# A change to a kernel

A Trainium2 kernel in raw Bass. Each change is traced through the code before it is run; then its result is given, and at the end why.

## The inputs

From the reference program:

~~~python
D_MODEL = 1024
BATCH = 1
SEQ = 512
DEPTH = 1
HEAD_DIM = 64
FOX_HEADS = 8
SWA_Q_HEADS = 8
SWA_KV_HEADS = 2
SWA_GROUP = SWA_Q_HEADS // SWA_KV_HEADS
WINDOW = 128
Q_BLOCK = 128
D_FF = 2816
ROPE_THETA = 10000.0
RMS_EPS = 1e-6
FOX_WIDTH = FOX_HEADS * HEAD_DIM
SWA_Q_WIDTH = SWA_Q_HEADS * HEAD_DIM
SWA_KV_WIDTH = SWA_KV_HEADS * HEAD_DIM
IN_SPLIT_SIZES = (FOX_WIDTH, FOX_WIDTH, FOX_WIDTH, FOX_HEADS, SWA_Q_WIDTH, SWA_KV_WIDTH, SWA_KV_WIDTH, D_MODEL, D_MODEL)
IN_COLS = sum(IN_SPLIT_SIZES)
kernel_name = "hybrid_fox_swa_sink_macaron"
_drawn_inputs = setup_inputs
def setup_inputs(seed: int = 0) -> dict:
    key = jax.random.key(seed)
    ks = jax.random.split(key, 20)
    f32 = jnp.float32
    def dense(k, fan_in, fan_out):
        return jax.random.normal(k, (DEPTH, fan_in, fan_out), f32) * fan_in ** -0.5
    def gain(k):
        return 1.0 + 0.05 * jax.random.normal(k, (DEPTH, D_MODEL), f32)
    return {
        "x": jax.random.normal(ks[0], (BATCH, SEQ, D_MODEL), f32),
        "ffn1_pre_g": gain(ks[1]),
        "ffn1_post_g": gain(ks[2]),
        "ffn1_w_gate": dense(ks[3], D_MODEL, D_FF),
        "ffn1_w_up": dense(ks[4], D_MODEL, D_FF),
        "ffn1_w_down": dense(ks[5], D_FF, D_MODEL),
        "mix_pre_g": gain(ks[6]),
        "mix_post_g": gain(ks[7]),
        "w_in": dense(ks[8], D_MODEL, IN_COLS),
        "fox_forget_bias": 1.0 + 3.0 * jax.random.uniform(ks[9], (DEPTH, FOX_HEADS), f32),
        "swa_sinks": 0.5 * jax.random.normal(ks[10], (DEPTH, SWA_Q_HEADS), f32),
        "w_branch_fox": dense(ks[11], FOX_WIDTH, D_MODEL),
        "w_branch_swa": dense(ks[12], SWA_Q_WIDTH, D_MODEL),
        "w_out": dense(ks[13], D_MODEL, D_MODEL),
        "ffn2_pre_g": gain(ks[14]),
        "ffn2_post_g": gain(ks[15]),
        "ffn2_w_gate": dense(ks[16], D_MODEL, D_FF),
        "ffn2_w_up": dense(ks[17], D_MODEL, D_FF),
        "ffn2_w_down": dense(ks[18], D_FF, D_MODEL),
    }
def setup_inputs(seed=0):
    import zlib
    import numpy as np
    out = dict(_drawn_inputs(seed))
    spreads = {}
    factors = {'swa_sinks': 8.0, 'ffn2_post_g': 3.62}
    for name, (base, spread) in spreads.items():
        noise = np.random.default_rng([zlib.crc32(name.encode()), seed]).standard_normal(out[name].shape)
        drawn = base * np.exp(spread * noise) if base else spread * noise
        out[name] = __import__('jax').numpy.asarray(drawn.astype(out[name].dtype))
    for name, factor in factors.items():
        out[name] = (out[name] * factor).astype(out[name].dtype)
    return out
~~~

## The kernel

This version passes the check below. Parts that the changes do not touch are left out, as marked.

~~~python
from contextlib import ExitStack
import numpy as np
import concourse.bass as bass
from concourse import mybir
F32 = mybir.dt.float32
F32R = mybir.dt.float32r
ACT = mybir.ActivationFunctionType
ALU = mybir.AluOpType
AX = mybir.AxisListType
P = 128
D = 1024
S = 512
F = 2816
DH = 64
HEADS = 8
KD = D // P
KF = F // P
TB = S // P
EPS = 1e-6
SCALE = DH ** -0.5
MASKED = -(2.0 ** 126)
DVE_TILES = 6
RING = 4
UNIT = 8 * P
DOWN_PARTS = (6, 5, 6, 5)
DOWN_FROM = (0, 6, 11, 17)
X_PARTS = ((0,), (1,), (2, 3), (4, 5), (6, 7))
# ... lines 28 to 34 stand in the diff
MIX_UNITS = OUT + KD
# ... lines 36 to 41 stand in the diff
            return ctx.enter_context(nc.sbuf_tensor(name, shape, dt))
        def sem(name):
            return ctx.enter_context(nc.semaphore(name))
        xs_hi = sb("xs_hi", [P, KD, S], F32R)
        xs_lo_at = -(-nc.sbuf_base // 32) * 32
        xs_lo = sb("xs_lo", [P, KD, S], F32R)
        h_hi = sb("h_hi", [P, KF, S], F32R)
        h_lo = sb("h_lo", [P, KF, S], F32R)
# ... lines 50 to 54 left out
        cum_r = sb("cum_r", [P, S], F32R)
        x = sb("x", [P, KD, S])
        raw = sb("raw", [P, RING, UNIT])
        tmp = sb("tmp", [P, 4, S])
        gate_b = sb("gate_b", [P, KD, S])
        rsb = sb("rsb", [P, S])
# ... lines 61 to 67 left out
        rs = sb("rs", [P, TB])
# ... lines 69 to 73 left out
        y = nc.alloc_sbuf_tensor_at("y", [P, KD, S], F32, offset=xs_lo_at)
        ps = ctx.enter_context(nc.psum_tensor("ps", [P, 8, S], F32))
# ... lines 76 to 79 left out
        v_hi = h_hi[:, T_V:T_V + 5, :].rearrange("p a b -> p (a b)").rearrange("p (t c) -> p t c", t=TB)
        v_lo = h_lo[:, T_V:T_V + 5, :].rearrange("p a b -> p (a b)").rearrange("p (t c) -> p t c", t=TB)
        pt_hi, pt_lo = h_hi[:, T_PT:T_PT + 4, :], h_lo[:, T_PT:T_PT + 4, :]
# ... lines 83 to 87 left out
        w_lo_made = sem("w_lo_made")
        w_used = sem("w_used")
# ... lines 90 to 95 left out
        pre = [{n: sem(f"pre{i}_{n}") for n in ("hi", "lo", "sq", "acc", "ss", "ms", "rs", "diag", "bc", "rsb")}
               for i in range(3)]
        post = [{n: sem(f"post{i}_{n}") for n in ("sq", "acc", "ss", "ms", "rs", "diag", "bc", "t", "x")}
                for i in range(3)]
        ffn = [{n: sem(f"ffn{i}_{n}") for n in ("scaled", "silu", "prod", "hi", "lo", "evac")} for i in range(2)]
        proj_evac = sem("proj_evac")
# ... lines 102 to 104 left out
        v_hi_made = sem("v_hi_made")
        rope_scaled = sem("rope_scaled")
        rope_parts = sem("rope_parts")
        fgate = sem("fgate")
        fgate_act = sem("fgate_act")
        fox = {n: sem(f"fox_{n}") for n in ("score", "max", "exp", "rec", "norm", "tr", "pth", "ptl", "pv", "oh", "ol")}
        swa = {n: sem(f"swa_{n}") for n in ("score", "rawmax", "max", "exp", "sum", "rec", "norm", "tr", "pth", "ptl",
                                            "pv", "oh")}
        mix_evac = sem("mix_evac")
# ... lines 114 to 129 left out
        def _(sp):
            def load(u0, i, src, elems):
                if not (isinstance(i, int) and u0 + RING * i < RING):
                    sp.wait_ge(w_lo_made, RING * i + (u0 - RING + 1))
# ... lines 134 to 186 left out
        def _(pe):
            def product(o, st, mv, first=False, last=False):
                nc.tensor.matmul(o, st[0], mv[0], start=first, stop=False, skip_group_check=True)
                nc.tensor.matmul(o, st[0], mv[1], start=False, stop=False, skip_group_check=True)
                return nc.tensor.matmul(o, st[1], mv[0], start=False, stop=last, skip_group_check=True)
            def wblock(u0, k, width=P):
                s = u0 % RING
                return w_hi[:, s, k * width:(k + 1) * width], w_lo[:, s, k * width:(k + 1) * width]
            def xtile(k, a=0, b=S):
                return xs_hi[:, k, a:b], xs_lo[:, k, a:b]
            def htile(k, a=0, b=S):
                return h_hi[:, k, a:b], h_lo[:, k, a:b]
# ... lines 199 to 214 left out
            def broadcast_factor(n, bank):
                pe.wait_ge(n["diag"], 1)
                nc.tensor.matmul(ps[:, bank, :], ones[:, :], tmp[:, 3, :], start=True, stop=True).then_inc(n["bc"], 1)
            def first_group(base, n, width):
                for k in range(KD // 2):
                    pe.wait_ge(n["lo"], k + 1)
                    for j in range(width):
                        if k == 0:
                            pe.wait_ge(w_lo_made, base + j + 1)
                        product(ps[:, j, :], wblock(base + j, k), xtile(k), first=(k == 0))
                for j in range(width):
# ... lines 226 to 229 left out
                    last.then_inc(w_used, 1)
            def project(u0, i, bank):
                pe.wait_ge(w_lo_made, RING * i + (u0 + 1))
                for k in range(KD):
                    last = product(ps[:, bank, :], wblock(u0, k), xtile(k), first=(k == 0), last=(k == KD - 1))
                last.then_inc(w_used, 1)
# ... lines 236 to 240 left out
            def run_ffn(base, f, npre, npost):
# ... lines 242 to 260 left out
                with pe.Fori(0, KD // 2) as i:
                    for j in range(2):
                        pe.wait_ge(f["evac"], 2 * i + (KF - 1 + j))
                        for c in range(4):
                            u0 = base + GATE_UP_UNITS + 4 * j + c
                            pe.wait_ge(w_lo_made, 8 * i + (u0 + 1))
# ... lines 267 to 270 left out
                            last.then_inc(w_used, 1)
                post_norm(npost)
            def gate_half(v, half):
                u0 = MIX + GATES + v
                if half == 0:
                    pe.wait_ge(w_lo_made, u0 + 1)
                    if v:
                        pe.wait_ge(gate_evac, v)
                for k in range(4 * half, 4 * half + 4):
                    last = product(ps[:, 7, :], wblock(u0, k), xtile(k), first=(k == 0), last=(k == KD - 1))
                if half:
                    last.then_inc(w_used, 1)
            def fox_masks(h):
                for b in range(TB):
                    if h:
                        pe.wait_ge(fox["exp"], 4 * (h - 1) + b + 1)
                    nc.tensor.matmul(ps[:, b, b * P:(b + 1) * P], ident_r[:, :], mask_r[:, 1, :],
                                     start=True, stop=False, skip_group_check=True)
            def fox_scores(h, blocks):
                r = DH * (h % 2)
                q, k = T_QA + h // 2, T_KA + h // 2
                for b in blocks:
# ... lines 293 to 296 left out
                    product(o, (h_hi[r:r + DH, q, b * P:n], h_lo[r:r + DH, q, b * P:n]),
                            (h_hi[r:r + DH, k, 0:n], h_lo[r:r + DH, k, 0:n]), last=True).then_inc(fox["score"], 1)
            def fox_transpose(h, blocks):
                for b in blocks:
                    pe.wait_ge(fox["norm"], 4 * h + b + 1)
                    if 4 * h + b >= 2:
                        pe.wait_ge(fox["ptl"], 4 * h + b - 1)
# ... lines 304 to 306 left out
                    last.then_inc(fox["tr"], 1)
            def fox_values(h):
                pe.wait_ge(fox["ptl"], 4 * (h + 1))
                if h:
                    pe.wait_ge(fox["ol"], h)
                c = P * (h // 2)
                for j in range(TB):
                    last = product(ps[:, 6, j * P:S], (v_hi[:, j, c:c + P], v_lo[:, j, c:c + P]),
                                   (pt_hi[:, j, j * P:S], pt_lo[:, j, j * P:S]), first=(j == 0), last=(j == TB - 1))
                last.then_inc(fox["pv"], 1)
            def swa_scores(h):
                r = DH * (h % 2)
                q = T_QB + h // 2
                if h == 0:
                    pe.wait_ge(fox["exp"], 4 * HEADS)
                elif h >= 2:
# ... lines 323 to 334 left out
                for b in range(TB):
                    k0, k1 = max(0, b - 1) * P, (b + 1) * P
                    last = product(place(b)[:, 2 * P - (k1 - k0):2 * P],
                                   (h_hi[r:r + DH, q, b * P:k1], h_lo[r:r + DH, q, b * P:k1]),
                                   (h_hi[r:r + DH, T_KB, k0:k1], h_lo[r:r + DH, T_KB, k0:k1]), last=True)
                last.then_inc(swa["score"], 1)
            def swa_transpose(h):
                pe.wait_ge(swa["norm"], h + 1)
                if h == 0:
                    pe.wait_ge(fox["ptl"], 4 * HEADS)
# ... lines 345 to 353 left out
            def swa_values(h):
                pe.wait_ge(swa["ptl"], 2 * (h + 1))
                if h == 0:
                    pe.wait_ge(fox["ol"], HEADS)
                else:
                    pe.wait_ge(mix_evac, h)
                c = P * (HEADS // 2)
                for j in range(TB):
                    n = min(2 * P, S - j * P)
                    last = product(ps[:, 6, j * P:j * P + n], (v_hi[:, j, c:c + P], v_lo[:, j, c:c + P]),
# ... lines 364 to 369 stand in the diff
                sum_squares(npre)
                project(MIX + K_A, 0, 4)
                broadcast_factor(npre, 7)
                project(MIX + K_A + 1, 0, 5)
                for t in (2, 3):
# ... lines 375 to 394 stand in the diff
                    for k in range(KD):
# ... lines 396 to 409 stand in the diff
                        fox_masks(h + 1)
                        fox_scores(h + 1, (0, 1))
                        fox_transpose(h, (2,))
                        fox_scores(h + 1, (2,))
                        fox_transpose(h, (3,))
                        fox_scores(h + 1, (3,))
# ... lines 416 to 449 stand in the diff
                        u0 = MIX + OUT + j
                        pe.wait_ge(w_lo_made, 4 * i + (u0 + 1))
                        pe.wait_ge(merged_lo, KD - 1)
                        for k in range(KD):
                            if k == KD - 1:
                                pe.wait_ge(merged_lo, KD)
                            last = product(ps[:, j % 2, :], wblock(u0, k), htile(T_MERGED + k),
                                           first=(k == 0), last=(k == KD - 1))
                        last.then_inc(w_used, 1)
# ... lines 459 to 464 left out
        def _(act):
            def split_hi(u0, i=0, elems=UNIT):
                s, n = loads_of(u0)
                act.wait_ge(w_loaded[s], 16 * i + n)
                if not (isinstance(i, int) and u0 + RING * i < RING):
                    act.wait_ge(w_used, RING * i + (u0 - RING + 1))
                nc.scalar.activation(w_hi[:, s, 0:elems], raw[:, s, 0:elems], ACT.Copy).then_inc(w_hi_made, 1)
            def copy_factor(n):
                act.wait_ge(n["bc"], 1)
                nc.scalar.activation(rsb[:, :], ps[:, 7, :], ACT.Copy).then_inc(n["rsb"], 1)
            def high_input(k, n, g):
                nc.scalar.activation(xs_hi[:, k, :], x[:, k, :], ACT.Copy, scale=gain[:, g, k:k + 1]).then_inc(n["hi"], 1)
# ... lines 477 to 480 left out
            def result_tile(d0, i, bank, n, g, used, evac, unit=None, at=0, elems=UNIT):
                d = i + d0
                act.wait_ge(w_used, used)
                act.wait_ge(n["acc"], d + 1)
                nc.scalar.activation(sq[:, d0 % 2, :], ps[:, bank, :], ACT.Square).then_inc(n["sq"], 1)
                if unit is not None:
                    split_hi(unit, at, elems)
                nc.scalar.activation(y[:, bass.ds(d, 1), :].rearrange("p a b -> p (a b)"), ps[:, bank, :], ACT.Copy,
                                     scale=gain[:, g, bass.ds(d, 1)]).then_inc(evac, 1)
# ... lines 490 to 494 left out
            def run_ffn(base, f, npre, npost, gpost, nnext, gnext, next_base):
                for j in range(4):
                    split_hi(base + 4 + j)
                copy_factor(npre)
                def activate(t, i=0):
# ... lines 500 to 502 left out
                    nc.scalar.activation(h_hi[:, bass.ds(i + t, 1), :].rearrange("p a b -> p (a b)"), tmp[:, 2, :],
                                         ACT.Copy).then_inc(f["hi"], 1)
                activate(0)
                activate(1)
                def tile(t, i):
                    for j in range(2):
                        split_hi(base + 2 * t + 4 + j, i)
                    activate(t, 2 * i)
                with act.Fori(0, (KF - 4) // 2) as i:
                    tile(2, i)
                    tile(3, i)
                for t in (KF - 2, KF - 1):
                    for j in range(2):
                        c = 2 * (t - KF + 2) + j
                        split_hi(base + GATE_UP_UNITS + c, 0, DOWN_PARTS[c] * P)
                    activate(t)
                def down(d0, i, sizes, u0):
                    used = 4 * i + (base + GATE_UP_UNITS + 4 * d0 + 4)
                    for c in range(3):
                        split_hi(u0 + c, i, sizes[c] * P)
                    result_tile(d0, i, d0 % 2, npost, gpost, used, f["evac"], u0 + 3, i, sizes[3] * P)
                u0 = base + GATE_UP_UNITS + 4
                with act.Fori(0, (KD - 2) // 2) as i:
# ... lines 526 to 534 left out
            def high_part(n, dst):
                if n < 8:
                    act.wait_ge(proj_evac, n + 1)
                else:
                    act.wait_ge(proj_val, n - 7)
                nc.scalar.activation(dst, tmp[:, 2 + n % 2, :], ACT.Copy).then_inc(proj_hi, 1)
            def fox_exp(h, blocks):
                for b in blocks:
                    act.wait_ge(fox["max"], 4 * h + b + 1)
                    if h:
                        act.wait_ge(fox["tr"], 4 * (h - 1) + b + 1)
                    n = (b + 1) * P
                    nc.scalar.activation(tmp[:, b, 0:n], ps[:, b, 0:n], ACT.Exp, bias=negmax[:, 0, b:b + 1],
                                         accum_out=rowsum[:, 0, b:b + 1]).then_inc(fox["exp"], 1)
            def swa_exp(h):
# ... lines 550 to 552 left out
                if h == 0:
                    act.wait_ge(fox["tr"], 4 * HEADS)
                elif h >= 2:
# ... lines 556 to 561 left out
            def run_mixer():
                for j in range(4):
                    split_hi(MIX + 4 + j)
                copy_factor(pre[1])
                for t in range(4):
                    high_part(t, h_hi[:, T_QA + t, :])
                for t in range(4):
                    split_hi(MIX + K_A + t + 4)
                    high_part(4 + t, h_hi[:, T_KA + t, :])
                split_hi(MIX + FG + 4)
                act.wait_ge(fgate, 3)
                nc.scalar.activation(tmp[0:HEADS, 1, :], tmp[0:HEADS, 1, :], ACT.Exp).then_inc(fgate_act, 1)
                act.wait_ge(fgate_act, 1)
                nc.scalar.activation(tmp[0:HEADS, 1, :], tmp[0:HEADS, 1, :], ACT.Ln, bias=1.0).then_inc(fgate_act, 1)
                act.wait_ge(fgate, 4)
# ... lines 577 to 592 stand in the diff
                                         scale=rs[:, t:t + 1]).then_inc(v_hi_made, 1)
                def fox_high(h, blocks):
                    for b in blocks:
                        act.wait_ge(fox["tr"], 4 * h + b + 1)
                        if b == 0 and h:
                            act.wait_ge(fox["pv"], h)
# ... lines 599 to 604 stand in the diff
                        fox_high(h, (0, 1))
                        fox_exp(h + 1, (0, 1))
                        fox_high(h, (2,))
                        fox_exp(h + 1, (2,))
                        fox_high(h, (3,))
                        fox_exp(h + 1, (3,))
# ... lines 611 to 617 stand in the diff
                                         ACT.Copy).then_inc(fox["oh"], 1)
                for h in range(HEADS):
                    for g, n in ((0, 512), (1, 384)):
                        act.wait_ge(swa["tr"], 2 * h + g + 1)
                        if g == 0 and h >= 2:
                            act.wait_ge(swa["pv"], h - 1)
                        if g == 0 and h < 2:
                            act.wait_ge(fox["pv"], HEADS)
                        nc.scalar.activation(ptb_hi[:, h % 2, 512 * g:512 * g + n], ps[:, 4 + g, 0:n],
# ... lines 627 to 638 stand in the diff
                        at = bass.ds(4 * i + j, 1)
                        for g in (x, gate_b):
                            v = g[:, at, :].rearrange("p a b -> p (a b)")
                            last = nc.scalar.activation(v, v, ACT.Sigmoid)
                        last.then_inc(gate_sig, 1)
                        split_hi(MIX + BRANCH + j + 4, i)
                        act.wait_ge(merged_val, 4 * i + (j + 1))
                        nc.scalar.activation(
                            h_hi[:, bass.ds(4 * i + (T_MERGED + j), 1), :].rearrange("p a b -> p (a b)"),
                            tmp[:, 2, :], ACT.Copy).then_inc(merged_hi, 1)
                with act.Fori(0, KD // 4) as i:
                    for j in range(4):
                        u0 = MIX + OUT + j
                        result_tile(j, 4 * i, j % 2, post[1], 3, 4 * i + (u0 + 1), mix_evac, u0 + 4, i)
                next_input(post[1], pre[2], 4)
            act.wait_ge(fills_made, 1)
            nc.scalar.activation(half[:, :], ones[:, 0:TB], ACT.Copy, scale=-0.5).then_inc(half_made, 1)
            act.wait_ge(gain_loaded, 16)
            for j, part in enumerate(X_PARTS):
# ... lines 658 to 660 left out
                if j == 0:
                    split_hi(FFN1)
                    split_hi(FFN1 + 1)
                for k in part:
                    square_input(k, pre[0])
            split_hi(FFN1 + 2)
            split_hi(FFN1 + 3)
            act.wait_ge(small_loaded, 64)
            nc.scalar.activation(ident_r[:, :], cst[:, 0:P], ACT.Copy)
            nc.scalar.activation(pick_r[:, :], cst[:, 4 * P:4 * P + HEADS], ACT.Copy)
            nc.scalar.activation(mask_r[:, :, :], cst[:, P:4 * P].rearrange("p (a b) -> p a b", a=3),
                                 ACT.Copy).then_inc(consts_split, 1)
# ... lines 673 to 676 left out
            nc.scalar.activation(rsb[:, :], ps[:, 7, :], ACT.Copy).then_inc(last_factor, 1)
        @block.vector
        def _(dve):
            def split_lo(u0, i=0, elems=UNIT):
                s = u0 % RING
                dve.wait_ge(w_hi_made, RING * i + (u0 + 1))
                nc.vector.tensor_tensor(w_lo[:, s, 0:elems], raw[:, s, 0:elems], w_hi[:, s, 0:elems].bitcast(F32),
                                        ALU.subtract).then_inc(w_lo_made, 1)
# ... lines 685 to 688 left out
            def mean_squares(n, bank, c):
                dve.wait_ge(n["ss"], 1)
                nc.vector.tensor_scalar(ms[:, :], ps[:, bank, 0:TB], c ** -2 / D, c ** -2 * EPS,
                                        ALU.mult, ALU.add).then_inc(n["ms"], 1)
            def diagonal(n):
                dve.wait_ge(n["rs"], 1)
                nc.vector.tensor_tensor(tmp[:, 3, :].rearrange("p (t q) -> p t q", t=TB),
                                        ident.unsqueeze(1).to_broadcast([P, TB, P]),
                                        rs[:, :].unsqueeze(2).to_broadcast([P, TB, P]), ALU.mult).then_inc(n["diag"], 1)
            def residual(n, evac, evacs, nnext, g, tiles):
                def scale(k):
# ... lines 700 to 707 left out
                scale(0)
                add(0)
                scale(1)
# ... lines 711 to 720 left out
            def run_ffn(base, f, npre, npost, nnext, gnext, next_base):
                nc.vector.memset(acc_post, 0.0).then_inc(npost["acc"], 1)
                for j in range(4):
                    split_lo(base + 4 + j)
# ... lines 725 to 727 left out
                def evacuate(t, i, bank):
                    dve.wait_ge(w_used, 2 * i + (base + 2 * t + 2))
                    nc.vector.tensor_tensor(tmp[:, 0, :], ps[:, bank, :], rsb[:, :], ALU.mult).then_inc(f["scaled"], 1)
                    nc.vector.tensor_tensor(tmp[:, 1, :], ps[:, bank + 1, :], rsb[:, :], ALU.mult).then_inc(f["evac"], 1)
# ... lines 732 to 735 left out
                    nc.vector.tensor_tensor(h_lo[:, bass.ds(i + t, 1), :].rearrange("p a b -> p (a b)"), tmp[:, 2, :],
                                            h_hi[:, bass.ds(i + t, 1), :].rearrange("p a b -> p (a b)").bitcast(F32),
# ... lines 738 to 740 left out
                def tile(t, i, bank):
                    for j in range(2):
                        split_lo(base + 2 * t + 4 + j, i)
                    evacuate(t, 2 * i, bank)
                tile(2, 0, 4)
                tile(3, 0, 2)
                with dve.Fori(0, (KF - 6) // 2) as i:
                    tile(4, i, 0)
                    tile(5, i, 2)
                for t in (KF - 2, KF - 1):
                    for j in range(2):
                        c = 2 * (t - KF + 2) + j
                        split_lo(base + GATE_UP_UNITS + c, 0, DOWN_PARTS[c] * P)
# ... lines 754 to 759 left out
                def down(d0, i, sizes, u0):
                    for c in range(3):
                        split_lo(u0 + c, i, sizes[c] * P)
                    add_tile(d0, i)
                    split_lo(u0 + 3, i, sizes[3] * P)
                u0 = base + GATE_UP_UNITS + 4
                with dve.Fori(0, (KD - 2) // 2) as i:
# ... lines 767 to 769 left out
                if nnext is not None:
                    for c in range(RING - 1):
                        split_lo(next_base + c)
                mean_squares(npost, 2, 0.5)
                if nnext is not None:
                    split_lo(next_base + RING - 1)
                diagonal(npost)
                residual(npost, f["evac"], KF + KD, nnext, gnext, KD if nnext is not None else DVE_TILES)
            def scaled_tile(n, bank, scale, u):
                dve.wait_ge(w_used, MIX + u + 1)
                nc.vector.scalar_tensor_tensor(tmp[:, 2 + n % 2, :], ps[:, bank, :], scale, rsb[:, :], ALU.mult,
                                               ALU.mult).then_inc(proj_evac, 1)
            def low_part(n, dst_hi, dst_lo):
                dve.wait_ge(proj_hi, n + 1)
                nc.vector.tensor_tensor(dst_lo, tmp[:, 2 + n % 2, :], dst_hi.bitcast(F32), ALU.subtract).then_inc(proj_lo, 1)
            def roped_tile(n, bank, scale, u):
                dve.wait_ge(w_used, MIX + u + 1)
                nc.vector.scalar_tensor_tensor(tmp[:, 0, :], ps[:, bank, :], scale, cos, ALU.mult, ALU.mult)
                for a in range(4):
                    r, o = 32 * a, 32 * (a ^ 1)
# ... lines 790 to 796 stand in the diff
                    dve.wait_ge(fox["score"], 4 * h + b + 1)
                    nc.vector.tensor_reduce(negmax[:, 0, b:b + 1], ps[:, b, 0:(b + 1) * P], AX.X, ALU.max,
                                            negate=True).then_inc(fox["max"], 1)
            def fox_recip(h, blocks):
                for b in blocks:
                    dve.wait_ge(fox["exp"], 4 * h + b + 1)
                    nc.vector.reciprocal(recip[:, 0, b:b + 1], rowsum[:, 0, b:b + 1]).then_inc(fox["rec"], 1)
# ... lines 804 to 818 left out
            def run_mixer():
                npre = pre[1]
                for j in range(4):
                    split_lo(MIX + 4 + j)
# ... lines 823 to 825 left out
                for n in range(4):
                    scaled_tile(n, n, SCALE, Q_A + n)
                    low_part(n, h_hi[:, T_QA + n, :], h_lo[:, T_QA + n, :])
                nc.vector.tensor_tensor(cos, cos, rsb[:, :], ALU.mult)
                nc.vector.tensor_tensor(sin, sin, rsb[:, :], ALU.mult).then_inc(rope_scaled, 1)
                for t in range(4):
                    n = 4 + t
                    split_lo(MIX + K_A + t + 4)
                    scaled_tile(n, (4, 5, 0, 1)[t], 1.0, K_A + t)
                    low_part(n, h_hi[:, T_KA + t, :], h_lo[:, T_KA + t, :])
                split_lo(MIX + FG + 4)
                dve.wait_ge(w_used, MIX + FG + 1)
                z, a, zero = tmp[0:HEADS, 0, :], tmp[0:HEADS, 1, :], tmp[0:HEADS, 2, :]
                nc.vector.memset(zero, 0.0)
                nc.vector.tensor_tensor(z, ps[0:HEADS, 6, :], rsb[0:HEADS, :], ALU.mult).then_inc(proj_evac, 1)
                dve.wait_ge(proj_evac, 9)
                nc.vector.tensor_scalar(z, z, fbias[:, 0:1], None, ALU.add).then_inc(fgate, 2)
                dve.wait_ge(fgate, 2)
                nc.vector.scalar_tensor_tensor(a, z, -1.0, z, ALU.mult, ALU.min).then_inc(fgate, 1)
                dve.wait_ge(fgate_act, 2)
                nc.vector.scalar_tensor_tensor(a, z, 0.0, a, ALU.min, ALU.subtract).then_inc(rope_parts, 1)
                dve.wait_ge(rope_parts, 1)
                nc.vector.tensor_tensor_scan(z, a, zero, 0.0, ALU.add, ALU.add).then_inc(fgate, 1)
                dve.wait_ge(fgate_act, 4)
                for r in (0, DH):
# ... lines 851 to 871 stand in the diff
                    last = nc.vector.scalar_tensor_tensor(v_lo[:, t, S:S + P], ps[:, 3, t * P:(t + 1) * P],
                                                          rs[:, t:t + 1], v_hi[:, t, S:S + P].bitcast(F32),
                                                          ALU.mult, ALU.subtract)
                last.then_inc(proj_evac, 1)
                def fox_low(h, blocks):
                    for b in blocks:
                        dve.wait_ge(fox["pth"], 4 * h + b + 1)
                        nc.vector.tensor_tensor(pt_lo[:, 0:b + 1, b * P:(b + 1) * P],
                                                ps[:, 4 + b % 2, 0:(b + 1) * P].rearrange("p (j q) -> p j q", q=P),
                                                pt_hi[:, 0:b + 1, b * P:(b + 1) * P].bitcast(F32),
                                                ALU.subtract).then_inc(fox["ptl"], 1)
                def gate_out(v):
                    dve.wait_ge(w_used, MIX + GATES + v + 1)
# ... lines 885 to 894 stand in the diff
                        fox_recip(h + 1, (0, 1))
                        fox_low(h, (2,))
                        fox_max(h + 1, (2,))
                        fox_low(h, (3,))
                        fox_max(h + 1, (3,))
                        fox_recip(h + 1, (2, 3))
                    else:
# ... lines 902 to 916 stand in the diff
                        nc.vector.tensor_tensor(ptb_lo[:, h % 2, 512 * g:512 * g + n], ps[:, 4 + g, 0:n],
                                                ptb_hi[:, h % 2, 512 * g:512 * g + n].bitcast(F32),
# ... lines 919 to 932 stand in the diff
                        dve.wait_ge(w_used, 4 * i + (MIX + BRANCH + j + 1))
                        dve.wait_ge(gate_sig, 4 * i + (j + 1))
                        at = bass.ds(4 * i + j, 1)
                        nc.vector.tensor_tensor(tmp[:, 0, :], ps[:, b, :], x[:, at, :].rearrange("p a b -> p (a b)"),
                                                ALU.mult).then_inc(branch_parts, 1)
                        nc.vector.tensor_tensor(tmp[:, 1, :], ps[:, b + 1, :],
                                                gate_b[:, at, :].rearrange("p a b -> p (a b)"),
                                                ALU.mult).then_inc(mix_evac, 1)
                        dve.wait_ge(mix_evac, 4 * i + (HEADS + j + 1))
                        nc.vector.tensor_tensor(tmp[:, 2, :], tmp[:, 0, :], tmp[:, 1, :], ALU.add).then_inc(merged_val, 1)
                        split_lo(MIX + BRANCH + j + 4, i)
                        dve.wait_ge(merged_hi, 4 * i + (j + 1))
                        at = bass.ds(4 * i + (T_MERGED + j), 1)
                        nc.vector.tensor_tensor(h_lo[:, at, :].rearrange("p a b -> p (a b)"), tmp[:, 2, :],
                                                h_hi[:, at, :].rearrange("p a b -> p (a b)").bitcast(F32),
                                                ALU.subtract).then_inc(merged_lo, 1)
                nc.vector.memset(acc_post, 0.0).then_inc(post[1]["acc"], 1)
                for j in range(KD):
                    if j < KD - 1:
# ... lines 952 to 954 left out
                        split_lo(MIX + OUT + j + 4)
                mean_squares(post[1], 2, 1.0)
                split_lo(FFN2 + RING - 1)
                diagonal(post[1])
                residual(post[1], mix_evac, HEADS + 2 * KD, pre[2], 4, KD)
            nc.vector.memset(ones[:, :], 1.0).then_inc(fills_made, 1)
            nc.vector.memset(cum_r[:, :].bitcast(F32), 0.0).then_inc(fills_made, 1)
            for k in range(KD):
                low_input(k, pre[0], 0)
                if k == 0:
                    split_lo(FFN1)
                    split_lo(FFN1 + 1)
            split_lo(FFN1 + 2)
            split_lo(FFN1 + 3)
# ... lines 969 to 974 left out
        def _(pool):
# ... lines 976 to 988 left out
            def power(n):
                pool.wait_ge(n["ms"], 1)
                nc.gpsimd.tensor_tensor(rs[:, :], ms[:, :], half[:, :], ALU.pow).then_inc(n["rs"], 1)
# ... lines 992 to 997 left out
            for h in range(HEADS):
                for b in range(TB):
                    pool.wait_ge(fox["rec"], 4 * h + b + 1)
                    n = (b + 1) * P
                    nc.gpsimd.tensor_scalar(tmp[:, b, 0:n], tmp[:, b, 0:n], recip[:, 0, b:b + 1], None,
                                            ALU.mult).then_inc(fox["norm"], 1)
# ... lines 1004 to 1013 left out
def tiles(w, rows):
    return w.reshape(rows, P, -1, P).transpose(2, 1, 0, 3).reshape(-1, P, rows * P)
def kernel(**inputs):
    import concourse.bacc as _bacc
    from concourse.bass_utils import run_bass_kernel_spmd as _run
    a = {k: np.asarray(v) for k, v in inputs.items()}
    def gate_up(n):
        g, u = tiles(a[f"ffn{n}_w_gate"][0], KD), tiles(a[f"ffn{n}_w_up"][0], KD)
        return np.ascontiguousarray(np.stack([g, u], axis=1).reshape(-1, P, UNIT))
    w_in = a["w_in"][0]
    fox = HEADS * DH
    cuts = np.cumsum([0, fox, fox, fox, HEADS, fox, P, P, D, D])
    q_a, k_a, v_a, f_a, q_b, k_b, v_b, gate_a, gate_b = (w_in[:, s:e] for s, e in zip(cuts[:-1], cuts[1:]))
    order = np.arange(HEADS).reshape(2, HEADS // 2).T.reshape(-1)
    q_b = q_b.reshape(D, HEADS, DH)[:, order].reshape(D, fox)
    w_swa = a["w_branch_swa"][0].reshape(HEADS, DH, D)[order].reshape(fox, D)
    f_wide = w_in[:, cuts[3]:cuts[3] + P]
# ... lines 1031 to 1038 stand in the diff
    i = np.arange(P)
    before = np.where(i[None, :] > i[:, None], 0.0, MASKED)
    same = np.where(i[None, :] <= i[:, None], 0.0, MASKED)
    pick = ((i[:, None] % 32 == np.arange(HEADS)[None, :]) & (i[:, None] % DH < 40)).astype(np.float32)
    consts = np.concatenate([np.eye(P), before, same, np.full((P, P), MASKED), pick], axis=1).astype(np.float32)
    inv = (np.float32(1.0) / np.float32(10000.0) ** (np.arange(0, DH, 2, dtype=np.float32) / np.float32(DH)))
    ang = (np.arange(S, dtype=np.float32)[:, None] * inv.astype(np.float32)[None, :]).T
    cos, sin = np.cos(ang), np.sin(ang)
    rope = np.stack([np.tile(cos, (4, 1)), np.tile(np.concatenate([sin, -sin]), (2, 1))], axis=1).astype(np.float32)
    arrays = {
        "x_in": a["x"][0].T.reshape(KD, P, S).transpose(1, 0, 2),
        "gu1": gate_up(1), "dn1": tiles(a["ffn1_w_down"][0], KF), "mixw": mixw,
        "gu2": gate_up(2), "dn2": tiles(a["ffn2_w_down"][0], KF), "gains": gains, "sinks": sinks,
        "forget_bias": a["fox_forget_bias"][0].reshape(HEADS, 1), "consts": consts, "rope": rope,
    }
    arrays = {k: np.ascontiguousarray(v) for k, v in arrays.items()}
    nc = _bacc.Bacc("TRN2", target_bir_lowering=False, num_devices=1, dynamic_dma_scratch_size=1024)
    args = [nc.dram_tensor(k, v.shape, F32, kind="ExternalInput").ap() for k, v in arrays.items()]
    x_kept = nc.dram_tensor("x_kept", (P, KD, S), F32).ap()
    out = nc.dram_tensor("out", (P, KD, S), F32, kind="ExternalOutput").ap()
    build(nc, *args, x_kept, out)
    r = _run(nc, [arrays], core_ids=[0])
    got = np.asarray(r.results[0]["out"])
    return np.ascontiguousarray(got.transpose(1, 0, 2).reshape(D, S).T)[None]
~~~

## The check

Each version is built for the chip and then run in the instruction-level simulator with its race detector on. The run must end, and the outputs must be finite and agree with the reference within bounds. A version can fail by a data race, a semaphore race, a deadlock, NaN or inf, wrong values, a read of memory that it has not written, or a refusal by the build. The simulator fills memory that was never written with NaN and refuses most reads of bytes that still belong to an earlier tile.

## Change 1, to the kernel above

~~~diff
--- before.py
+++ after.py
@@ -28,7 +28,7 @@
 GATE_UP_UNITS = 2 * KF
 DOWN_UNITS = 4 * KD
 FFN_UNITS = GATE_UP_UNITS + DOWN_UNITS
-Q_A, K_A, FG, V_A, Q_B, K_B, V_B = 0, 4, 8, 9, 13, 17, 18
+Q_A, K_A, FG, Q_B, K_B, V_A, V_B = 0, 4, 8, 9, 13, 14, 18
 GATES = 19
 BRANCH = GATES + 2 * KD
 OUT = BRANCH + KD
@@ -36,6 +36,7 @@
 FFN1, MIX, FFN2 = 0, FFN_UNITS, FFN_UNITS + MIX_UNITS
 T_QA, T_QB, T_KA, T_KB, T_V, T_PT = 0, 4, 8, 12, 13, 18
 T_MERGED = 8
+V_BANKS = (4, 5, 6, 2)
 def build(nc, x_in, gu1, dn1, mixw, gu2, dn2, gains, sinks, forget_bias, consts, rope, x_kept, out):
     with ExitStack() as ctx:
         def sb(name, shape, dt=F32):
@@ -364,6 +365,20 @@
                                    (ptb_hi[:, h % 2, 256 * j:256 * j + n], ptb_lo[:, h % 2, 256 * j:256 * j + n]),
                                    first=(j == 0), last=(j == TB - 1))
                 last.then_inc(swa["pv"], 1)
+            def branch_a(d):
+                pe.wait_ge(w_lo_made, MIX + BRANCH + d + 1)
+                if d == 0:
+                    pe.wait_ge(fox["ol"], HEADS)
+                for k in range(4):
+                    product(ps[:, 2 * (d % 2), :], wblock(MIX + BRANCH + d, k), htile(T_QA + k),
+                            first=(k == 0), last=(k == 3))
+            def branch_b(d):
+                for k in range(4):
+                    if d == 0 and k == 3:
+                        pe.wait_ge(mix_evac, HEADS)
+                    last = product(ps[:, 2 * (d % 2) + 1, :], wblock(MIX + BRANCH + d, 4 + k), htile(T_QB + k),
+                                   first=(k == 0), last=(k == 3))
+                last.then_inc(w_used, 1)
             def run_mixer():
                 npre = pre[1]
                 first_group(MIX + Q_A, npre, 4)
@@ -375,20 +390,19 @@
                     pe.wait_ge(proj_evac, t - 1)
                     project(MIX + K_A + t, 0, t - 2)
                 project(MIX + FG, 0, 6)
-                pe.wait_ge(proj_evac, 6)
+                for t, (bank, n) in enumerate(((2, 3), (3, 4), (0, 7), (1, 8))):
+                    pe.wait_ge(proj_evac, n)
+                    project(MIX + Q_B + t, 0, bank)
+                project(MIX + K_B, 0, 7)
+                pe.wait_ge(proj_evac, 10)
                 for u in range(4):
                     pe.wait_ge(w_lo_made, MIX + V_A + u + 1)
                     for kk in range(2):
                         k = 2 * u + kk
                         for t in range(TB):
-                            last = product(ps[:, 2 + t, :], xtile(k, t * P, (t + 1) * P), wblock(MIX + V_A + u, kk, S),
-                                           first=(k == 0), last=(k == KD - 1))
+                            last = product(ps[:, V_BANKS[t], :], xtile(k, t * P, (t + 1) * P),
+                                           wblock(MIX + V_A + u, kk, S), first=(k == 0), last=(k == KD - 1))
                     last.then_inc(w_used, 1)
-                for t, (bank, n) in enumerate(((0, 7), (1, 8), (6, 9), (7, 9))):
-                    pe.wait_ge(proj_evac, n)
-                    project(MIX + Q_B + t, 0, bank)
-                pe.wait_ge(proj_evac, 10)
-                project(MIX + K_B, 0, 2)
                 pe.wait_ge(proj_evac, 11)
                 pe.wait_ge(w_lo_made, MIX + V_B + 1)
                 for t in range(TB):
@@ -396,14 +410,17 @@
                         last = product(ps[:, 3, t * P:(t + 1) * P], xtile(k, t * P, (t + 1) * P),
                                        wblock(MIX + V_B, k), first=(k == 0), last=(k == KD - 1))
                 last.then_inc(w_used, 1)
+                pe.wait_ge(proj_evac, 14)
+                gate_half(0, 0)
+                gate_half(0, 1)
                 pe.wait_ge(proj_evac, 19)
                 pe.wait_ge(proj_lo, 13)
                 pe.wait_ge(fgate, 5)
                 pe.wait_ge(consts_split, 1)
                 fox_masks(0)
                 fox_scores(0, range(TB))
-                gate_half(0, 0)
-                gate_half(0, 1)
+                gate_half(1, 0)
+                gate_half(1, 1)
                 for h in range(HEADS):
                     if h + 1 < HEADS:
                         fox_transpose(h, (0, 1))
@@ -416,34 +433,30 @@
                     else:
                         fox_transpose(h, range(TB))
                         swa_scores(0)
-                    gate_half(h + 1, 0)
+                    gate_half(h + 2, 0)
                     fox_values(h)
-                    gate_half(h + 1, 1)
+                    gate_half(h + 2, 1)
                 for h in range(HEADS):
                     if h + 1 < HEADS:
                         swa_scores(h + 1)
+                    else:
+                        branch_a(0)
                     swa_transpose(h)
-                    if h < HEADS - 1:
-                        gate_half(HEADS + h + 1, 0)
+                    if h < HEADS - 3:
+                        gate_half(HEADS + h + 2, 0)
+                        swa_values(h)
+                        gate_half(HEADS + h + 2, 1)
+                    elif h < HEADS - 1:
+                        gate_half(2 * HEADS - 1, h - (HEADS - 3))
+                        swa_values(h)
                     else:
-                        gate_half(2 * HEADS - 1, 1)
-                    swa_values(h)
-                    if h < HEADS - 2:
-                        gate_half(HEADS + h + 1, 1)
-                with pe.Fori(0, KD // 4) as i:
-                    for j in range(4):
-                        b = 2 * (j % 2)
-                        pe.wait_ge(mix_evac, 4 * i + (HEADS - 1 + j))
-                        u0 = MIX + BRANCH + j
-                        pe.wait_ge(w_lo_made, 4 * i + (u0 + 1))
-                        for k in range(4):
-                            product(ps[:, b, :], wblock(u0, k), htile(T_QA + k), first=(k == 0), last=(k == 3))
-                        for k in range(4):
-                            if k == 3:
-                                pe.wait_ge(mix_evac, HEADS)
-                            last = product(ps[:, b + 1, :], wblock(u0, 4 + k), htile(T_QB + k),
-                                           first=(k == 0), last=(k == 3))
-                        last.then_inc(w_used, 1)
+                        branch_a(1)
+                        swa_values(h)
+                for d in range(KD):
+                    if d >= 2:
+                        pe.wait_ge(mix_evac, HEADS + d - 1)
+                        branch_a(d)
+                    branch_b(d)
                 with pe.Fori(0, KD // 4) as i:
                     for j in range(4):
                         pe.wait_ge(mix_evac, 4 * i + (HEADS + KD - 1 + j))
@@ -577,16 +590,16 @@
                 for r in (0, DH):
                     nc.scalar.activation(cum_r[r:r + HEADS, :], tmp[0:HEADS, 0, :], ACT.Copy,
                                          scale=-1.0).then_inc(fgate_act, 1)
-                for u in range(4):
-                    split_hi(MIX + V_A + u + 4)
-                for t in range(TB):
-                    nc.scalar.activation(v_hi[:, t, 0:S], ps[:, 2 + t, :], ACT.Copy,
-                                         scale=rs[:, t:t + 1]).then_inc(v_hi_made, 1)
                 for t in range(4):
                     split_hi(MIX + Q_B + t + 4)
                     high_part(8 + t, h_hi[:, T_QB + t, :])
                 split_hi(MIX + K_B + 4)
                 high_part(12, h_hi[:, T_KB, :])
+                for u in range(4):
+                    split_hi(MIX + V_A + u + 4)
+                for t in range(TB):
+                    nc.scalar.activation(v_hi[:, t, 0:S], ps[:, V_BANKS[t], :], ACT.Copy,
+                                         scale=rs[:, t:t + 1]).then_inc(v_hi_made, 1)
                 split_hi(MIX + V_B + 4)
                 for t in range(TB):
                     nc.scalar.activation(v_hi[:, t, S:S + P], ps[:, 3, t * P:(t + 1) * P], ACT.Copy,
@@ -599,6 +612,7 @@
                         nc.scalar.activation(pt_hi[:, 0:b + 1, b * P:(b + 1) * P],
                                              ps[:, 4 + b % 2, 0:(b + 1) * P].rearrange("p (j q) -> p j q", q=P),
                                              ACT.Copy).then_inc(fox["pth"], 1)
+                split_hi(MIX + GATES + 4)
                 fox_exp(0, range(TB))
                 for h in range(HEADS):
                     if h + 1 < HEADS:
@@ -611,7 +625,7 @@
                     else:
                         fox_high(h, range(TB))
                         swa_exp(0)
-                    split_hi(MIX + GATES + h + 4)
+                    split_hi(MIX + GATES + h + 5)
                     act.wait_ge(fox["pv"], h + 1)
                     r = DH * (h % 2)
                     nc.scalar.activation(h_hi[r:r + DH, T_QA + h // 2, :], ps[r:r + DH, 6, :],
@@ -627,12 +641,12 @@
                                              ACT.Copy).then_inc(swa["pth"], 1)
                     if h + 1 < HEADS:
                         swa_exp(h + 1)
-                        split_hi(MIX + GATES + HEADS + h + 4)
+                    if h != HEADS - 2:
+                        split_hi(MIX + GATES + HEADS + min(h, HEADS - 2) + 5)
                     act.wait_ge(swa["pv"], h + 1)
                     r = DH * (h % 2)
                     nc.scalar.activation(h_hi[r:r + DH, T_QB + h // 2, :], ps[r:r + DH, 6, :],
                                          ACT.Copy).then_inc(swa["oh"], 1)
-                split_hi(MIX + BRANCH + 3)
                 act.wait_ge(gate_evac, 2 * KD)
                 with act.Fori(0, KD // 4) as i:
                     for j in range(4):
@@ -790,7 +804,7 @@
                     last = nc.vector.scalar_tensor_tensor(tmp[o:o + 32, 1, :], ps[r:r + 32, bank, :], scale,
                                                           sin[r:r + 32, :], ALU.mult, ALU.mult)
                 last.then_inc(proj_evac, 1)
-                dve.wait_ge(proj_evac, 14 + n - 8)
+                dve.wait_ge(proj_evac, n + 2)
                 nc.vector.tensor_tensor(tmp[:, 2 + n % 2, :], tmp[:, 0, :], tmp[:, 1, :], ALU.add).then_inc(proj_val, 1)
             def fox_max(h, blocks):
                 for b in blocks:
@@ -851,21 +865,21 @@
                     last = nc.vector.scalar_tensor_tensor(cum_r[r + 32:r + 32 + HEADS, :], z, -1.0,
                                                           cum_r[0:HEADS, :].bitcast(F32), ALU.mult, ALU.subtract)
                 last.then_inc(fgate, 1)
+                dve.wait_ge(rope_scaled, 1)
+                for t in range(4):
+                    split_lo(MIX + Q_B + t + 4)
+                    roped_tile(8 + t, (2, 3, 0, 1)[t], SCALE, Q_B + t)
+                    low_part(8 + t, h_hi[:, T_QB + t, :], h_lo[:, T_QB + t, :])
+                split_lo(MIX + K_B + 4)
+                roped_tile(12, 7, 1.0, K_B)
+                low_part(12, h_hi[:, T_KB, :], h_lo[:, T_KB, :])
                 for u in range(4):
                     split_lo(MIX + V_A + u + 4)
                 for t in range(TB):
                     dve.wait_ge(v_hi_made, t + 1)
-                    nc.vector.scalar_tensor_tensor(v_lo[:, t, 0:S], ps[:, 2 + t, :], rs[:, t:t + 1],
+                    nc.vector.scalar_tensor_tensor(v_lo[:, t, 0:S], ps[:, V_BANKS[t], :], rs[:, t:t + 1],
                                                    v_hi[:, t, 0:S].bitcast(F32), ALU.mult,
                                                    ALU.subtract).then_inc(proj_evac, 1)
-                dve.wait_ge(rope_scaled, 1)
-                for t in range(4):
-                    split_lo(MIX + Q_B + t + 4)
-                    roped_tile(8 + t, (0, 1, 6, 7)[t], SCALE, Q_B + t)
-                    low_part(8 + t, h_hi[:, T_QB + t, :], h_lo[:, T_QB + t, :])
-                split_lo(MIX + K_B + 4)
-                roped_tile(12, 2, 1.0, K_B)
-                low_part(12, h_hi[:, T_KB, :], h_lo[:, T_KB, :])
                 split_lo(MIX + V_B + 4)
                 dve.wait_ge(v_hi_made, 2 * TB)
                 for t in range(TB):
@@ -885,10 +899,12 @@
                     nc.vector.tensor_tensor((x, gate_b)[v % 2][:, v // 2, :], ps[:, 7, :], rsb[:, :],
                                             ALU.mult).then_inc(gate_evac, 1)
                 dve.wait_ge(x_saved, 16)
+                gate_out(0)
+                split_lo(MIX + GATES + 4)
                 fox_max(0, range(TB))
                 fox_recip(0, range(TB))
                 for h in range(HEADS):
-                    gate_out(h)
+                    gate_out(h + 1)
                     if h + 1 < HEADS:
                         fox_low(h, (0, 1))
                         fox_max(h + 1, (0, 1))
@@ -902,15 +918,16 @@
                         fox_low(h, range(TB))
                         swa_max(0)
                         swa_recip(0)
-                    split_lo(MIX + GATES + h + 4)
+                    split_lo(MIX + GATES + h + 5)
                     dve.wait_ge(fox["oh"], h + 1)
                     r = DH * (h % 2)
                     nc.vector.tensor_tensor(h_lo[r:r + DH, T_QA + h // 2, :], ps[r:r + DH, 6, :],
                                             h_hi[r:r + DH, T_QA + h // 2, :].bitcast(F32),
                                             ALU.subtract).then_inc(fox["ol"], 1)
                 for h in range(HEADS):
-                    if h < HEADS - 1:
-                        gate_out(HEADS + h)
+                    if h != HEADS - 2:
+                        gate_out(HEADS + min(h, HEADS - 2) + 1)
+                    if h + 1 < HEADS:
                         swa_max(h + 1)
                     for g, n in ((0, 512), (1, 384)):
                         dve.wait_ge(swa["pth"], 2 * h + g + 1)
@@ -919,14 +936,13 @@
                                                 ALU.subtract).then_inc(swa["ptl"], 1)
                     if h + 1 < HEADS:
                         swa_recip(h + 1)
-                        split_lo(MIX + GATES + HEADS + h + 4)
+                    if h != HEADS - 2:
+                        split_lo(MIX + GATES + HEADS + min(h, HEADS - 2) + 5)
                     dve.wait_ge(swa["oh"], h + 1)
                     r = DH * (h % 2)
                     nc.vector.tensor_tensor(h_lo[r:r + DH, T_QB + h // 2, :], ps[r:r + DH, 6, :],
                                             h_hi[r:r + DH, T_QB + h // 2, :].bitcast(F32),
                                             ALU.subtract).then_inc(mix_evac, 1)
-                gate_out(2 * HEADS - 1)
-                split_lo(MIX + BRANCH + 3)
                 with dve.Fori(0, KD // 4) as i:
                     for j in range(4):
                         b = 2 * (j % 2)
@@ -1031,8 +1047,8 @@
     v_units = v_a.reshape(4, 2, P, fox).transpose(0, 2, 1, 3).reshape(4, P, UNIT)
     branch = np.concatenate([tiles(a["w_branch_fox"][0], 4), tiles(w_swa, 4)], axis=2)
     gates = np.stack([tiles(gate_a, KD), tiles(gate_b, KD)], axis=1).reshape(-1, P, UNIT)
-    mixw = np.concatenate([tiles(q_a, KD), tiles(k_a, KD), tiles(f_wide, KD), v_units, tiles(q_b, KD),
-                           tiles(k_b, KD), tiles(v_b, KD), gates, branch, tiles(a["w_out"][0], KD)], axis=0)
+    mixw = np.concatenate([tiles(q_a, KD), tiles(k_a, KD), tiles(f_wide, KD), tiles(q_b, KD), tiles(k_b, KD),
+                           v_units, tiles(v_b, KD), gates, branch, tiles(a["w_out"][0], KD)], axis=0)
     gains = np.stack([a[n][0].reshape(KD, P).T for n in ("ffn1_pre_g", "ffn1_post_g", "mix_pre_g", "mix_post_g",
                                                          "ffn2_pre_g", "ffn2_post_g")], axis=1)
     sinks = np.broadcast_to(a["swa_sinks"][0][order], (P, HEADS))
~~~

### Trace

1. Hunks in diff order.
 - Unit constants: Q_B=9..12, K_B=13, V_A=14..17, V_B=18. GATES stays 19, BRANCH is 35, OUT is 43.
 - `V_BANKS = (4, 5, 6, 2)`.
 - PE gains `branch_a` (banks 0/2) and `branch_b` (banks 1/3, `w_used`).
 - PE mixer: Q_B into banks 2, 3, 0, 1; K_B into 7; then V_A; V_B in 3; gate 0 before the fox scores; all gates one place earlier; branch halves 0 and 1 inside the last swa trip; the branch loop unrolled.
 - ACT: same reorder of splits and high parts, one extra `split_hi(MIX + GATES + 4)`, shifted gate splits.
 - DVE: `proj_evac` wait becomes `n + 2`; same reorder; `gate_out(0)` early; shifted gate_outs and splits.
 - Host: `mixw` concatenated in the new order.

2. Does the host order match the units? The pieces have q_a 4, k_a 4, f 1, q_b 4, k_b 1, v_units 4 and v_b 1 units. That gives starts 0, 4, 8, 9, 13, 14, 18, equal to the constants. Every piece is UNIT wide. The loads in lines 134 to 186 are left out.

3. `proj_evac` by hand on DVE: Q_A gives 1..4, K_A 5..8, z gives 9. Roped tiles n=8..12 now give 10..14, and `dve.wait_ge(proj_evac, n + 2)` asks 10..14, so each wait covers the two halves in tmp 0 and tmp 1. V_A gives 15..18 and V_B's last gives 19. PE's final `pe.wait_ge(proj_evac, 19)` still means everything.

4. PSUM reuse on PE.
 - Q_B t=0 into bank 2 waits 3 (Q_A n=2 read). t=1 into bank 3 waits 4. t=2 into bank 0 waits 7 (K_A t=2, n=6, used bank 0). t=3 into bank 1 waits 8.
 - K_B into bank 7: the earlier content is the broadcast factor, read by `copy_factor` on ACT. `proj_evac` 8 has been waited for, and those DVE ops multiply by `rsb`, which that ACT copy writes. The DVE wait on it falls in lines 823 to 825, left out; a reader of `rsb` needs it already.
 - V_A waits 10: bank 4 was free at 5, bank 5 at 6, bank 6 (FG) at 9, bank 2 (Q_B t=0, n=8) at 10. All four are covered by one number.
 - V_B in bank 3 waits 11, which is n=9, the reader of Q_B t=1.
 - Gate 0 in bank 7 waits 14, which is n=12, the reader of K_B.

5. Do roped tiles clobber tmp still needed by the forget gate? They write tmp 0. ACT reads `tmp[0:HEADS, 0, :]` for `cum_r` and raises `fgate_act` to 4; DVE waits 4 before its own `cum_r` ops. DVE's last z read is followed by `split_lo(MIX + Q_B + 4)` and then the write, on a strict FIFO engine where the next op starts after the pipe empties, as the Trainium skill's VectorE page says. A read before a later write is kept by that. `zero` in tmp 2 was consumed by the scan, whose completion ACT's wait on fgate 4 shows.

6. Weight ring order on ACT and DVE. K_A and FG splits make units 8..12, Q_B makes 13..16, `K_B + 4` = 17, V_A makes 18..21, V_B makes 22, the new one 23. Fox trips h=0, 4, 7 make 24, 28, 31. Swa trips h=0..5 make 32..37, h=6 is skipped, h=7 makes 19+8+6+5=38. The branch loops begin at `BRANCH + j + 4` = 39. No unit is missed or doubled, and DVE lists the same sequence.

7. Is V_A finished when ACT reads it? `split_hi` of unit 21 waits `w_used` at MIX+18, so unit 17 is done. V_B: unit 22 waits MIX+19. `v_lo` waits `v_hi_made` t+1 and later 2*TB, so ACT and DVE do not meet in a bank.

8. Can the projections stall? PE V_A unit 14 was split at Q_B t=1, which needs unit 10 used. Unit 17 needs K_B (13) used, which precedes V_A on PE. V_B's unit 18 needs unit 14 used. Gate 0's unit 19 needs unit 15. Each dependence points backwards in PE order.

9. Fox phase. PE: gate 0, scores 0, gate 1, then gate h+2 in trip h. Gate 1 waits `gate_evac` 1, which is `gate_out(0)`, placed ahead of `fox_max(0, ...)` and needing only gate 0 and `x_saved`. Both engines then split unit 23, needing gate 0 used. Trip 0: gate 2 waits `gate_evac` 2, from `gate_out(1)` at the top of DVE trip 0; gate 1 precedes the PE loop. Trip 4: gate 6, `gate_out(5)`, split 28 needing unit 24 = gate 5, finished in PE trip 3. Trip 7: gate 9, `gate_out(8)`. No circle.

10. Swa phase. PE trips 0..4 do gates 10..14, trip 5 half 0 of gate 15, trip 6 half 1. DVE does `gate_out(9 + h)` for h=0..5 and 15 at h=7. Gate 14 half 0 at trip 4 waits 14, which is `gate_out(13)` at the top of DVE trip 4; gate 13 ended in PE trip 3. Gate 15 waits 15, `gate_out(14)` in DVE trip 5. DVE trip 7 needs gate 15, used in PE trip 6. ACT trip 7 splits 38, needing unit 34 = gate 15, before its `pv` wait; already issued on PE. Gate 15 spans `swa_values(5)`, `swa_scores(7)` and `swa_transpose(6)`, all in other banks, so no `first_mm` clears its bits.

11. Does `branch_a(0)` overwrite live scores in bank 0? The `place` lines are left out. The removed waits, mix_evac 7 before banks 0/1 and 8 before 2/3, put head 6 in 0/1 and head 7 in 2/3. `branch_a(0)` follows `swa_values(6)`, which waited `swa["ptl"]` 14, behind transpose, norm and exp of head 6. `branch_a(1)` in bank 2 follows `swa_transpose(7)`, which waits norm 8, behind exp 7. Its operands are fox outputs, closed by `pe.wait_ge(fox["ol"], HEADS)`. Units 35 and 36 were split in trips 3 and 4, so neither wait hangs.

12. Branch loop. `branch_b(0)` k=0..2 reads heads 0..5; `swa_values(7)` waited mix_evac 7; k=3 waits 8. d=2 waits 9, the merge of d=0, which reads both banks. d=7 waits 14, merge of d=5. Unit 39 is split after branch 0 is used and merge 0, before PE's `branch_a(4)`. `w_used` rises only in `branch_b`, in unit order. OUT then waits 15 for bank 0 and 16 for bank 1, still right. Merged tiles 8..15 overwrite K and V only after `swa_values(7)`, through `w_used`.

13. Operands are of the same kinds as before, no buffer grows. The riskiest new access is `branch_a(0)` into bank 0 during head 7, closed by the norm and `ptl` chain waited in trip 6; next is K_B in bank 7, resting on an unseen `rsb` wait. No fault was found, so the forecast is that the version passes.

Verdict before the run: it passes the check (chance of passing: 90 in 100).

### Result

The version failed with a data race.

~~~text
RaceCondition: Single-core race (core 0)
WRITE(tmp) without proper synchronization with prior op READ(tmp) which is DVE instruction #252, but this WRITE is only synchronized with DVE instructions through #250.
Prior Instruction I-5150 : DVE TensorScalarPtr out=[dt.float32r@cum_r_set+49152:[[512, 8], [1, 512]]] in=[dt.float32@tmp_set:[[2048, 8], [1, 512]], -1, dt.float32@cum_r_set:[[512, 8], [1, 512]]] op0=AluOpType.mult reverse0=False op1=AluOpType.subtract reverse1=False apply_transpose=False is_tensor_scalar_addr=False is_scalar_tensor_tensor=True is_tensor_tensor_scan=False negate_second_output=False  update:S[fgate]++1
Current Instruction I-5155 : DVE TensorScalarPtr wait:S[w_used]>=86 out=[dt.float32@tmp_set:[[2048, 128], [1, 512]]] in=[dt.float32@ps_set+1024:[[4096, 128], [1, 512]], 0.125, dt.float32@gate_b_set:[[4096, 128], [1, 512]]] op0=AluOpType.mult reverse0=False op1=AluOpType.mult reverse1=False apply_transpose=False is_tensor_scalar_addr=False is_scalar_tensor_tensor=True is_tensor_tensor_scan=False negate_second_output=False 
~~~

## Trying a fix

The message sets the DVE's `wait:S[w_used]>=86` write of `tmp` against its earlier #252, with synchronization only through #250. With MIX = 76, 86 is MIX + Q_B + 1: the first operation of `roped_tile(8, ...)`, writing tmp 0. Offset 49152 / 512 is partition 96, so #252 is the r = DH `cum_r` operation, reading `z` in tmp 0 and raising `fgate` to 5. The `fgate_act` wait reaches only back to the scan. Before, Q_B began at unit 13, whose `split_lo` followed these reads, so `w_used` proved them finished. With Q_B at 9, that split precedes them. Step 5 trusted queue order. The repair needs a wait for #252 before the first roped tile; `fgate` 5 is its own signal and keeps the new order.

~~~diff
--- before.py
+++ after.py
@@ -867,4 +867,5 @@
                 last.then_inc(fgate, 1)
                 dve.wait_ge(rope_scaled, 1)
+                dve.wait_ge(fgate, 5)
                 for t in range(4):
                     split_lo(MIX + Q_B + t + 4)
~~~

The printed `fgate` increments are 2 + 1 + 1 + 1 = 5, all issued by DVE before the wait, so it cannot deadlock and covers both `cum_r` reads of `z`. ACT's wait for 4 precedes the last increment through `fgate_act`, so no count is disturbed. Later tmp 0 and tmp 1 reuse is ordered through `proj_val`, `proj_hi` and the `low_part` wait. The remaining risk is a race hidden behind this one, likely in the earlier branch halves, whose `place` lines are unseen. Chance of passing: 88 in 100.

The patched version passed the check.

The run confirms that the one added wait clears the reported race and that no second fault shows under this check; the patched version was not run on a chip. The patch cures the fault and keeps the new order. The risk the forecast put in the branch halves, a guess at left-out lines, did not show.

## Why change 1 failed

The rule comes from the message: queue order on DVE does not count as synchronization, even for a read before a later write. A later DVE instruction that overwrites what an earlier one read needs a wait on a semaphore raised at or after the last read, or an explicit drain.

Before the change, `split_lo(MIX + V_A + u + 4)` at u = 0 made unit 13 after those reads. PE's `project` of Q_B waited for it, so the count that `roped_tile` awaited carried the order back to DVE.

Whether a chip is harmed is open. The Trainium skill's VectorE page measures stale read-after-write without a semaphore and says one intervening op removes it, and one stands here; but the hazard here is a write after a read. By that page's model, an instruction whose output starts in another quadrant than the last output into the same memory is held until every earlier one has finished. `split_lo` of unit 13 writes from partition 0 after #252 wrote from partition 96, so the model would hold it; the check does not count that order.

The trace in hindsight. Step 5 found the right pair, tmp slot 0 read as z and rewritten by `roped_tile`, and closed it wrongly: "A read before a later write is kept by that." It took the pipe-empty statement on the VectorE page as an ordering guarantee. The same page warns that the DRAIN is not a data-visibility fence and that an instruction which is not held starts earlier.

Asking which wait certifies `fgate` 5 would have shown the gap. Before the write DVE waits for `fgate_act` 4, `rope_scaled` 1, `w_hi_made` for unit 13 and `w_used`, and none of these increments is ordered after the last `cum_r` operation. Step 8 had already placed the split of unit 14 at Q_B t=1, so the distance between a unit's split and its use was in hand. The `proj_evac` counts of step 3 hold, but in `roped_tile` the wait for them stands behind the write of tmp 0, too late for the reads of z.

To carry over. When a change reorders blocks that share a scratch tile on one engine, or the units their waits count, follow the first overwrite back to a semaphore raised at or after the last earlier read. Recompute what each counter wait proves, since the moved block may have supplied that order through another engine.
